# A change to a kernel

A Trainium2 kernel in raw Bass. Each change is traced through the code before it is run; then its result is given, and at the end why.

## The inputs

From the reference program:

~~~python
D_MODEL = 1024
BATCH = 1
SEQ = 512
DEPTH = 2
DEC_BATCH = 8
DEC_SEQ = 16
PAST_LEN = 128
CHUNK = 64
EPS = 1e-6
BRANCHES = 4
A_HEADS = 8
A_KV_HEADS = 2
A_GROUP = A_HEADS // A_KV_HEADS
A_HEAD_DIM = 64
WINDOW = 128
A_WIN_CHUNKS = WINDOW // CHUNK
A_SCALE = A_HEAD_DIM ** -0.5
N_BUCKETS = 32
MAX_DISTANCE = 128
POOL_WINDOWS = (2, 4, 8, 16)
POOL_GROUPS = 4
POOL_GROUP_DIM = 128
POOL_WIDTH = POOL_GROUPS * POOL_GROUP_DIM
POOL_HIST = max(POOL_WINDOWS) - 1
C_HEADS = 8
C_Q_RANK = 256
C_KV_RANK = 128
C_NOPE_DIM = 64
C_ROPE_DIM = 32
C_V_DIM = 64
C_SCALE = (C_NOPE_DIM + C_ROPE_DIM) ** -0.5
ROPE_BASE = 10000.0
Q_BLOCK = 128
CONV_WIDTH = 512
CONV_K = 31
D_FF = -(-8 * D_MODEL // (3 * 256)) * 256
IN_SIZES = (A_HEADS * A_HEAD_DIM, A_KV_HEADS * A_HEAD_DIM, A_KV_HEADS * A_HEAD_DIM, POOL_WIDTH,
            C_Q_RANK, C_KV_RANK, C_ROPE_DIM, 2 * CONV_WIDTH, BRANCHES * D_MODEL)
IN_COLS = sum(IN_SIZES)
kernel_name = 'hybrid_streaming_encoder_step'
~~~

The reference program's inputs, by name, type and shape:

~~~text
x_prompt: float32 [1, 512, 1024]
x_sample: float32 [8, 16, 1024]
cache_mla_ckv: float32 [2, 8, 128, 128]
cache_mla_kpe: float32 [2, 8, 128, 32]
cache_swa_k: float32 [2, 8, 128, 2, 64]
cache_swa_v: float32 [2, 8, 128, 2, 64]
state_pool: float32 [2, 8, 15, 512]
state_conv: float32 [2, 8, 30, 512]
norm_mix: float32 [2, 1024]
norm_ffn: float32 [2, 1024]
norm_final: float32 [1024]
w_in: float32 [2, 1024, 6816]
swa_sinks: float32 [2, 8]
rel_bias: float32 [32, 8]
w_o_a: float32 [2, 512, 1024]
w_pool: float32 [2, 4, 128, 128]
pool_scale: float32 [2, 512]
w_o_b: float32 [2, 512, 1024]
c_q_norm: float32 [2, 256]
w_uq: float32 [2, 256, 768]
c_kv_norm: float32 [2, 128]
w_uk: float32 [2, 128, 512]
w_uv: float32 [2, 128, 512]
w_o_c: float32 [2, 512, 1024]
conv_w: float32 [2, 31, 512]
conv_b: float32 [2, 512]
conv_ln_g: float32 [2, 512]
conv_ln_b: float32 [2, 512]
w_o_d: float32 [2, 512, 1024]
w_out: float32 [2, 1024, 1024]
w_ff_gate: float32 [2, 1024, 2816]
w_ff_up: float32 [2, 1024, 2816]
w_ff_down: float32 [2, 2816, 1024]
~~~

## The kernel

This version passes the check below. Parts that the changes do not touch are left out, as marked.

~~~python
import math
from contextlib import ExitStack
import concourse.bass as bass
import numpy as np
from concourse import mybir
F32 = mybir.dt.float32
F32R = mybir.dt.float32r
ACT = mybir.ActivationFunctionType
ALU = mybir.AluOpType
AX = mybir.AxisListType
P = 128
L = 2
DM = 1024
KT = DM // P
NP = 512
NB, NQ = 8, 16
NS = NB * NQ
T = NP + NS
# ... lines 19 to 28 left out
TAPS = 31
CH, PH = TAPS - 1, 15
# ... lines 31 to 34 left out
UW = DM
HW = UW // 2
RING = 5
RAW_UNITS = (4, 3)
UNIT_ORDER = (0, 1, 2, 3, 8, 9, 4, 5, 6, 7) + tuple(range(10, 22))
PLACE = {u: n for n, u in enumerate(UNIT_ORDER)}
BIG = float(2.0 ** 100)
V_GMIX, V_GFFN, V_CQN, V_CKVN, V_PSC, V_CB, V_LNG, V_LNB, V_CW, V_SNKP, V_SNKS, NVEC = (
    0, 8, 16, 18, 19, 23, 27, 31, 35, 159, 163, 164)
A_UNITS = 22
M_PAIRS = 4 * KT
CB = 4 * NH + NB
UNITS = A_UNITS + 2 * M_PAIRS + KT
# ... lines 48 to 101 left out
SPLIT_PAIRS = (2, 3, 4, 5, 6, 7)
# ... lines 103 to 112 left out
class Quad:
    def __init__(self, kind, n, index, nk, pair=None, out=None, pairs=None):
        self.kind, self.n, self.index, self.nk = kind, n, index, nk
        self.pair, self.out, self.pairs = pair, out, pairs
        self.g = self.units = 0
        self.before = self.after = None
def _ff_operands():
    ops, loads, quads, units = [], [], [], []
    pool = dve = 0
    def add(load, start, cols, by_pool, summed=None, quad=None):
# ... lines 123 to 130 left out
    def unit(tiles):
        loads.append(Load(tiles, 1))
        units.append(len(ops))
        first = min(4, (tiles + 1) // 2) if tiles < 6 else 4
        add(len(loads) - 1, 0, first * P, True)
        add(len(loads) - 1, first * P, (tiles - first) * P, True)
    def quad(q):
# ... lines 138 to 140 left out
        for i, (load, start, summed) in enumerate(((a, 0, None), (a + 1, HW, F_SUM3), (a, 0, F_SUM2), (a + 1, 0, None),
                                                   (a, HW, F_SUM1), (a + 1, 0, F_SUM4), (a + 1, HW, None))):
            add(load, start, cols, i in POOL_OPS[q.kind], summed, q)
# ... lines 144 to 146 left out
    last, units_since = None, len(units)
    for step in FF_FLOW:
        new = []
        if step[0] in ("gate", "up"):
            new.append(Quad(step[0], len(ops), q, 4, pair=step[1]))
            q += 1
        elif step[0] == "downs":
            for i in range(KT // 2):
                new.append(Quad("down", len(ops) + 7 * i, d, len(step[1]), out=i, pairs=step[1]))
# ... lines 156 to 160 left out
        for v in new:
            v.g, v.before, v.units = len(quads), last, units_since
            if last is not None and not units_since:
                last.after = v
            last, units_since = v, 0
# ... lines 166 to 169 left out
GATE_UP = {(v.pair, v.kind): v for v in FF_QUADS if v.kind != "down"}
DOWNS = {(v.pairs, v.out): v for v in FF_QUADS if v.kind == "down"}
# ... lines 172 to 175 left out
    def __init__(self, sem, per_layer, credit=0):
        self.sem, self.per, self.credit = sem, per_layer, credit
    def at(self, layer, k):
        return layer * self.per + (k + self.credit)
def encoder(nc, io):
    ctx = ExitStack()
    with ctx:
# ... lines 183 to 187 left out
        at = 0
        h_hi, at = sb("h_hi", [P, KT, T], F32R, at)
        h_lo, at = sb("h_lo", [P, KT, T], F32R, at)
        w_raw, w_hi, w_lo = [None] * 2, [None] * 2, [None] * 2
        raw, t_sum = [None] * 4, [None] * 4
        for s in range(2):
            w_raw[s], at = sb(f"w_raw{s}", [P, UW], F32, at)
            raw[s] = w_raw[s]
        for s in range(2):
            w_hi[s], at = sb(f"w_hi{s}", [P, UW], F32R, at)
            w_lo[s], at = sb(f"w_lo{s}", [P, UW], F32R, at)
            if s == 0:
                raw[2], _ = sb("w_raw2", [P, UW], F32, at - 2 * UW * 4)
                raw[3], _ = sb("w_raw3", [P, UW], F32, at - UW * 4)
            else:
                t_sum[F_SUM3], _ = sb("w_sum3", [P, HW], F32, at - 2 * UW * 4)
                t_sum[F_SUM2], _ = sb("w_sum2", [P, HW], F32, at - 2 * UW * 4 + HW * 4)
                t_sum[F_SUM4], _ = sb("w_sum4", [P, HW], F32, at - UW * 4)
        x, at = sb("x", [P, KT, T], F32, at)
        ident, at = sb("ident", [P, P], F32, at)
        ones, at = sb("ones", [P, P], F32, at)
        dup, at = sb("dup", [64, P], F32, at)
        cs, at = sb("cos_sin", [P, T], F32, at)
        bias_p_at = at
        bias_p, at = sb("bias_prompt", [P, 4, P], F32, at)
        bias_s, at = sb("bias_sample", [P, SKEYS], F32, at)
        vec, at = sb("vec", [P, NVEC], F32, at)
        gfin, at = sb("gain_final", [P, KT], F32, at)
        gmix, at = sb("gain_mix", [P, L * KT], F32, at)
        pinv, at = sb("pool_first", [P, 4, 16], F32, at)
        eps, at = sb("eps", [P, 1], F32, at)
        unused, at = sb("unused", [P, 1], F32, at)
        rcol, at = sb("rstd_tokens", [P, T // P], F32, at)
        sg, at = sb("gate", [P, T], F32, at)
        t2a, at = sb("prod0", [P, T], F32, at)
        t2b, at = sb("prod1", [P, T], F32, at)
        t2 = [t2a, t2b]
        sq_at = at
        sq0, at = sb("square0", [P, T], F32, at)
        sq1, at = sb("square1", [P, T], F32, at)
        sq = [sq0, sq1]
        rstd_at = at
        rstd, at = sb("rstd", [P, T], F32, at)
        ff_at = at
        wuq, at = sb("w_uq", [P, 2, NH * P], F32, at)
        wuk, at = sb("w_uk", [P, NH, P], F32, at)
        wuv, at = sb("w_uv", [P, NH * 64], F32, at)
        wpl_at = at
        wpl, at = sb("w_pool", [P, 4, P], F32, at)
        kTs_at = at
        kTs, at = sb("k_sample", [P, NB, SKEYS], F32, at)
        Vs_at = at
        Vs, at = sb("v_sample", [SKEYS, NB, P], F32, at)
        ccT, at = sb("ckv_cache_t", [P, NB, PAST], F32, at)
        cct, at = sb("ckv_cache_tok", [P, NB, P], F32, at)
        kpc, at = sb("kpe_cache", [P, NB, PAST], F32, at)
        ntk, at = sb("ckv_new_tok", [P, NB, P], F32, at)
# ... lines 245 to 248 left out
        cvs, oe = sb("conv_sample", [P, 4, NB, CH + NQ], F32, oe)
# ... lines 250 to 281 left out
        oTs, _ = sb("o_latent_sample", [P, NH, NS], F32, cq_at)
# ... lines 283 to 285 left out
        pw0p, pw1p, pws, pld = sq0, sq1, t2b, [t2a, sg]
        pw0s = pws[:, 0:NB * (PH + NQ)].rearrange("p (b t) -> p b t", b=NB)
        pw1s = pws[:, NB * (PH + NQ):2 * NB * (PH + NQ)].rearrange("p (b t) -> p b t", b=NB)
        S, PT = [sq0, sq1], [t2b, rstd]
# ... lines 290 to 318 left out
        gb, fb = [sg, t2a], [t2b, sq1]
# ... lines 320 to 349 left out
        def signal(name, per, credit=0):
            return Signal(sem(name), per, credit)
# ... lines 352 to 379 left out
        glu1 = sem("second_glu")
        hi_ready = signal("h_high", 3 * KT)
        h_ready = signal("h_split", 3 * KT, 1)
        vec_loaded = signal("vec_loaded", 16)
        bias_loaded = signal("bias_loaded", 16 * (2 + NH))
        wts_loaded = signal("small_weights_loaded", 64)
        cache_loaded = signal("caches_loaded", 80)
# ... lines 387 to 393 stand in the diff
        pool_step = signal("pool_step", 32)
        pooled = signal("pooled", 4)
        ckv_ready = signal("ckv_ready", 1)
        cq_ready = signal("cq_ready", 2)
        kpe_rot = signal("kpe_rotated", 1)
        pads = signal("pads_zeroed", 3)
        wukt_loaded = signal("w_uk_t_loaded", 16)
# ... lines 401 to 457 left out
        def pool_out_s(g):
            return pbs[:, g, :, :].rearrange("p b t -> p (b t)")[:, 0:NS]
        def window_out(t):
            return qT[:, 0:4 * NP].rearrange("p (n t q) -> p n t q", t=4, q=64)[:, :, t, :]
        def window_out_s(t):
            return oc[:, t * NS:(t + 1) * NS]
# ... lines 464 to 472 left out
        def heads(ap):
            return ap.rearrange("p (h q) -> p h q", q=NQ)
# ... lines 475 to 490 left out
        def block_count(pair, name, order):
            return len(order) * SPLIT_PAIRS.index(pair) + order.index(name) + 1
# ... lines 493 to 496 left out
        def read_unit(eng, l, u):
            eng.wait_ge(g_free[u % 2].sem, g_free[u % 2].at(l, 2 * (u // 2) + 2))
        @block.sync
        def _(eng):
# ... lines 501 to 509 left out
            for l in range(L):
# ... lines 511 to 514 left out
                eng.dma_start(vec[:, :], one("vec")).then_inc(vec_loaded.sem, 16)
                def unit(index, s, src, width):
                    eng.wait_ge(w_split.sem, w_split.at(l, index * 2 - 2))
# ... lines 518 to 520 left out
                for s in range(2 if l else 0):
                    unit(s, s, layer_of(io["ws_in"], l * A_UNITS + s), UW)
# ... lines 523 to 527 left out
                with eng.Fori(1, A_UNITS // 2) as i:
                    for s in range(2):
                        unit(i * 2 + s, s, layer_of(io["ws_in"], l * A_UNITS + i * 2 + s), UW)
# ... lines 531 to 535 left out
                read_unit(eng, l, 16)
                read_unit(eng, l, 17)
# ... lines 538 to 541 left out
                eng.dma_start(one("o_v_s")[:, :, PAST - NQ:PAST], heads(vT[:, NP:T])).then_inc(kv_out.sem, 16)
                eng.dma_start(one("o_k_s")[:, :, 0:PAST - NQ], one("k_full")[:, :, NQ:PAST]).then_inc(outs.sem, 16)
                eng.dma_start(one("o_v_s")[:, :, 0:PAST - NQ], one("v_full")[:, :, NQ:PAST]).then_inc(outs.sem, 16)
                with eng.Fori(0, KT // 2) as i:
                    for s in range(2):
                        unit(i * 2 + (A_UNITS + s), s, layer_of(io["ws_gate"], l * M_PAIRS + i * 2 + s), UW)
                with eng.Fori(0, KT // 2) as i:
                    for s in range(2):
                        unit(i * 2 + (A_UNITS + KT + s), s, layer_of(io["ws_proj"], l * M_PAIRS + i * 2 + s), 4 * P)
                def merge_units(first, last):
                    with eng.Fori(first, last) as i:
                        unit(i * 2 + A_UNITS, 0, layer_of(io["ws_gate"], l * M_PAIRS + i), UW)
                        unit(i * 2 + (A_UNITS + 1), 1, layer_of(io["ws_proj"], l * M_PAIRS + i), 4 * P)
# ... lines 555 to 558 left out
                with eng.Fori(0, KT // 2) as i:
                    for s in range(2):
                        unit(i * 2 + (A_UNITS + 2 * M_PAIRS + s), s,
                             layer_of(io["ws_out"], l * KT + i * 2 + s), UW)
                full, down, narrow = l * N_FULL, l * N_DOWN3, l * KT
                last = l * KT
                for r, load in enumerate(FF_LOADS):
# ... lines 566 to 574 left out
                    if width == UW:
# ... lines 576 to 582 left out
                    else:
                        dst, src, last = raw[r % 4][:, 0:width], layer_of(io["ws_fd"], last), last + 1
# ... lines 585 to 590 left out
        def _(eng):
            eng.sem_inc(w_split.sem, w_split.credit)
            eng.sem_inc(lo_pool.sem, lo_pool.credit)
            for l in range(L):
                def split(pair, s, width):
                    eng.wait_ge(w_loaded[s].sem, w_loaded[s].at(l, pair * 16 + 16))
                    for part, cols in enumerate(parts(width)):
                        done = unit_done if part else part_done
                        eng.wait_ge(done.sem, done.at(l, pair * 2 + (s - 1)))
                        eng.sem_inc(passed["pool"], 1)
                        eng.tensor_copy(w_hi[s][:, cols], w_raw[s][:, cols]).then_inc(w_high.sem, 1)
                        eng.wait_ge(w_high.sem, w_high.at(l, pair * 4 + (2 * s + part + 1)))
                        eng.tensor_tensor(w_lo[s][:, cols], w_raw[s][:, cols],
                                          w_hi[s][:, cols].bitcast(F32), ALU.subtract).then_inc(w_split.sem, 1)
                def pairs(first, count, w0, w1):
# ... lines 606 to 612 stand in the diff
                pairs(A_UNITS // 2 + M_PAIRS, KT // 2, UW, UW)
                for n, op in enumerate(FF_OPS):
                    if op.pool:
                        src, hi, lo = ff_operand(n)
                        eng.wait_ge(op_high.sem, op_high.at(l, n + 1))
                        eng.tensor_tensor(lo, src, hi.bitcast(F32), ALU.subtract).then_inc(lo_pool.sem, 1)
        @block.tensor
        def _(eng):
# ... lines 621 to 630 left out
            def product(l, unit, dst, s, k, kk, hi, lo, first=True, last=True):
# ... lines 632 to 634 left out
                for part, (w, r) in enumerate(((wh, hi), (wh, lo), (wl, hi))):
                    for hf, cols in halves:
                        mm = eng.matmul(dst[:, hf, 0:HALF], w, r[k][:, cols] if r in (xu_hi, xu_lo) else r[:, k, cols],
                                        start=first and k == 0 and part == 0,
                                        stop=last and k == kk - 1 and part == 2)
# ... lines 640 to 643 left out
            def products(l, unit, dst, s, kk, hi, lo, first=True, last=True, ready=None):
                for k in range(kk):
                    if ready:
                        ready(k)
                    product(l, unit, dst, s, k, kk, hi, lo, first, last)
# ... lines 649 to 654 left out
            def spread_factor(l, a):
                for g, first, last in spreads:
                    eng.wait_ge(spread_ready.sem, spread_ready.at(l, 2 * a + g + 1))
                    bank = fill(l, ("norm", a, g))
                    eng.matmul(bank[:, 0:(last - first) * P], ones[:, :], t2b[:, first * P:last * P],
# ... lines 660 to 664 left out
            for l in range(L):
# ... lines 666 to 686 left out
                with eng.Fori(3, A_UNITS // 2) as i:
# ... lines 688 to 690 left out
                def merge_tiles(n, first, last):
                    unit = n * 2 + A_UNITS
                    for t in range(first, last):
                        if t % KT == 0:
                            psum(t // KT, n + A_UNITS // 2)
# ... lines 696 to 703 left out
                def first_gate(m, first=0, last=KT):
                    if first == 0:
                        psum(m % 2, A_UNITS // 2 + m // 2)
                    for t in range(first, last):
                        product(l, A_UNITS + m, G[m % 2], m % 2, t, KT, h_hi, h_lo)
                def first_projection(m):
                    psum(m % 2, A_UNITS // 2 + KT // 2 + m // 2)
                    for t in range(4):
                        if m == 0:
                            eng.wait_ge(o_split.sem, o_split.at(l, t + 1))
                        product(l, A_UNITS + KT + m, G[m % 2], m % 2, t, 4, o_hi, o_lo)
# ... lines 715 to 728 left out
                def pool(g):
                    eng.wait_ge(pooled.sem, pooled.at(l, g + 1))
                    for hf, cols in halves:
                        bank = fill(l, ("pool", g, hf))
                        eng.matmul(bank[:, 0:HALF], wpl[:, g, :], pld[g % 2][:, cols], start=True, stop=True)\
                           .then_inc(side.sem, 1)
# ... lines 735 to 740 stand in the diff
                lnv = sq_tiles(0, 4)
                colsum("lnv", lnv, 0, 0)
                colsum("lnv", lnv, 1, 0)
                first_gate(1, 0, 2)
                colsum("lnv", lnv, 2, 0)
                first_gate(1, 2, 4)
# ... lines 747 to 781 left out
                read_unit(eng, l, 17)
# ... lines 783 to 837 left out
                read_unit(eng, l, 20)
                read_unit(eng, l, 21)
# ... lines 840 to 879 left out
                def sample_queries(h):
                    bank = fill(l, ("Cl", h))
                    eng.matmul(heads(bank[:, 0:NS]), wuk[:, h, :], qps[:, :, h, :], start=True, stop=True)\
# ... lines 883 to 1003 left out
                with eng.Fori(1, KT) as m:
                    unit = m * 2 + (A_UNITS + 6 * KT)
                    psum(0, m + (A_UNITS // 2 + 3 * KT))
                    products(l, unit, G[0], 0, KT, h_hi, h_lo)
                    psum(1, m + (A_UNITS // 2 + 3 * KT))
                    products(l, unit + 1, G[1], 1, 4, o_hi, o_lo)
                u0, p0 = A_UNITS + 2 * M_PAIRS, A_UNITS // 2 + M_PAIRS
# ... lines 1011 to 1013 left out
                def weights(n):
                    op = FF_OPS[n]
                    split = lo_pool if op.pool else lo_dve
                    eng.wait_ge(split.sem, split.at(l, op.count))
# ... lines 1018 to 1035 left out
                def block_product(v, i, dst, name, fresh):
                    tiles, wh, wl = weights(v.n + i)
                    for k in range(tiles):
                        if v.kind == "down":
                            hi, lo = f_hi[v.pairs[k], name][:, :], f_lo[v.pairs[k], name][:, :]
                            if v.out == 0:
                                eng.wait_ge(block_split.sem, block_split.at(l, block_count(v.pairs[k], name, LOWS)))
# ... lines 1043 to 1051 left out
                def quad(v):
# ... lines 1053 to 1055 left out
                    elif b.kind == "gate":
                        eng.wait_ge(gate_act.sem, gate_act.at(l, 2 * b.index + 1))
                    elif b.kind == "up":
                        eng.wait_ge(up_first.sem, up_first.at(l, b.index // 2 + 1))
                    else:
                        eng.wait_ge(x_add.sem, x_add.at(l, 6 * b.index + 3))
# ... lines 1062 to 1064 left out
                    elif b.kind == "down":
                        eng.wait_ge(x_add.sem, x_add.at(l, 6 * b.index + 1))
                    elif b.kind == "up":
                        eng.wait_ge(up_second.sem, up_second.at(l, b.index // 2 + 1))
                    else:
                        eng.wait_ge(p_sum.sem, p_sum.at(l, 2 * b.index + 1))
# ... lines 1071 to 1088 left out
                for step in FF_FLOW:
                    if step[0] in ("gate", "up"):
                        last = GATE_UP[step[1], step[0]]
                        quad(last)
# ... lines 1093 to 1095 left out
                    else:
                        first = step[1]
                        for m in range(KT):
                            if m == 2:
                                eng.wait_ge(up_first.sem, up_first.at(l, last.index // 2 + 1))
                                eng.wait_ge(ff_value.sem, ff_value.at(l, 2 * last.pair + 2))
                            if m == 1:
                                eng.wait_ge(p_copy.sem, p_copy.at(l, 5 * last.g + 4))
                                eng.wait_ge(up_second.sem, up_second.at(l, last.index // 2 + 1))
# ... lines 1105 to 1116 left out
        def _(eng):
# ... lines 1118 to 1132 left out
            def row_factor(l, a):
# ... lines 1134 to 1136 left out
                for g, first, last in spreads:
                    bank = filled(eng, l, ("norm", a, g))
                    eng.activation(rstd[:, first * P:last * P], bank[:, 0:(last - first) * P], ACT.Copy)\
# ... lines 1140 to 1163 left out
            for l in range(L):
# ... lines 1165 to 1168 left out
                eng.dma_start(cvs[:, :, :, :].rearrange("p g b t -> p (g b) t"), layer_of(io["conv_hist"], l))\
                   .then_inc(conv_hist.sem, 16)
                for k in range(KT):
                    h_high(l, k)
                if l:
                    read_unit(eng, l, 0)
# ... lines 1175 to 1193 left out
                read_unit(eng, l, 2)
                eng.activation(gate1, gate1, ACT.Sigmoid).then_inc(gate1_done.sem, 1)
                def pool_copy(i):
                    g, free = take(PLACE[8 + i])
                    eng.activation(pbp[:, i, PH:PH + HALF], g[:, 0, 0:HALF], ACT.Copy).then_inc(free, 1)
                    eng.activation(pbp[:, i, PH + HALF:PH + NP], g[:, 1, 0:PT1], ACT.Copy)
                    eng.activation(pbs[:, i, :, PH:PH + NQ], heads(g[:, 1, PT1:HALF]), ACT.Copy).then_inc(free, 1)
# ... lines 1201 to 1203 left out
                for i in range(2, 4):
                    g, free = take(PLACE[2 * i])
                    if i == 2:
                        eng.wait_ge(glu0.sem, glu0.at(l, 1))
                    else:
                        read_unit(eng, l, PLACE[2 * i - 1])
# ... lines 1210 to 1213 left out
                read_unit(eng, l, PLACE[7])
                out = lambda name: layer_of(io[name], l)
                eng.dma_start(out("o_conv_p"), cvp[:, :, NP:NP + CH]).then_inc(hist_out.sem, 16)
                eng.dma_start(out("o_conv_s"), cvs[:, :, :, :].rearrange("p g b t -> p (g b) t"))\
                   .then_inc(hist_out.sem, 16)
                read_unit(eng, l, 10)
                read_unit(eng, l, 11)
# ... lines 1221 to 1237 left out
                eng.activation(kTs[:, :, 64:SKEYS], heads(g[:, 1, PT1:HALF]), ACT.Copy).then_inc(free, 1)
                copy_unit(17, vT)
                for t in range(4):
# ... lines 1241 to 1246 left out
                    eng.activation(qs, heads(g[:, 1, PT1:HALF]), ACT.Copy).then_inc(free, 1)
                def merge_gate(n):
                    eng.wait_ge(unit_done.sem, unit_done.at(l, n * 2 + (A_UNITS + 1)))
                    eng.wait_ge(g_free[1].sem, g_free[1].at(l, n * 2 + A_UNITS))
                    for hf, cols in halves:
                        eng.activation(sg[:, cols], G[0][:, hf, 0:HALF], ACT.Sigmoid).then_inc(g_free[0].sem, 1)
                def branch_high(br, prompt, sample):
                    eng.wait_ge(unit_done.sem, unit_done.at(l, A_UNITS + 2 * KT * br))
                    for t in range(4):
                        eng.activation(as_part(br, o_hi[:, t, 0:NP]), prompt(t), ACT.Copy)
                        eng.activation(o_hi[:, t, NP:T], sample(t), ACT.Copy).then_inc(o_high.sem, 1)
                def first_gate(m):
                    eng.wait_ge(unit_done.sem, unit_done.at(l, A_UNITS + m + 1))
# ... lines 1260 to 1262 left out
                def pool(g):
                    gain = vec[:, V_PSC + g:V_PSC + g + 1]
# ... lines 1265 to 1286 left out
                read_unit(eng, l, 12)
                square(4, ckvT[:, :], 3)
                stds(l, lambda hf: ("lnv", hf), 4 * P)
                read_unit(eng, l, 14)
                read_unit(eng, l, 15)
# ... lines 1292 to 1294 left out
                for t in range(4):
                    eng.wait_ge(ln_scaled.sem, ln_scaled.at(l, t + 1))
                    eng.activation(y[:, t, :], y[:, t, :], ACT.Silu, bias=vec[:, V_LNB + t:V_LNB + t + 1])\
# ... lines 1298 to 1380 left out
                def sample_queries(h):
                    bank = filled(eng, l, ("Cl", h))
                    eng.activation(qls[:, :, h, :], heads(bank[:, 0:NS]), ACT.Copy).then_inc(freed(("Cl", h)), 1)
# ... lines 1384 to 1405 left out
                def s_out(b):
                    bank = filled(eng, l, ("Sv", b))
                    eng.activation(oTs[:, :, NQ * b:NQ * b + NQ], heads(bank[:, 0:P]), ACT.Copy)\
                       .then_inc(freed(("Sv", b)), 1)
                def prompt_high(t):
                    if t == 0:
                        evacuated(eng, l, ("Cv", NH - 2))
                        evacuated(eng, l, ("Cv", NH - 1))
                        eng.wait_ge(unit_done.sem, unit_done.at(l, A_UNITS + 2 * KT * BRANCH_C))
# ... lines 1415 to 1452 left out
                for k in range(KT):
                    x_added(k, A_UNITS // 2 + M_PAIRS)
                    square_x(l, 0, k)
                    eng.activation(hu_hi[:, k, :], x[:, k, :], ACT.Copy, scale=vec[:, V_GFFN + k:V_GFFN + k + 1])\
# ... lines 1457 to 1525 left out
                def quad(v):
                    n, b, gate = v.n, v.before, v.kind == "gate"
                    split = v.kind == "up" and v.pair in SPLIT_PAIRS
                    follows = b is not None and not v.units and b.kind == "up" and b.pair in SPLIT_PAIRS
                    def done(i):
                        eng.wait_ge(op_done.sem, op_done.at(l, n + i + 1))
                    done(0)
# ... lines 1533 to 1541 left out
                    done(1)
                    if b is not None and b.kind == "down":
                        eng.wait_ge(x_add.sem, x_add.at(l, 6 * b.index + 5))
                    elif b is not None and b.kind == "up":
                        eng.wait_ge(ff_value.sem, ff_value.at(l, 2 * b.pair + 1))
                    elif b is not None:
                        eng.wait_ge(p_sum.sem, p_sum.at(l, 2 * b.index + 2))
                    copied(QW, QZ)
                    cast(n + 6)
                    done(2)
                    if b is not None and b.kind == "down":
                        eng.wait_ge(x_add.sem, x_add.at(l, 6 * b.index + 6))
# ... lines 1554 to 1558 left out
                    done(3)
# ... lines 1560 to 1565 left out
                    done(4)
                    copied(QV, u4)
                    cast(n + 9)
                    if split:
                        block_high_made(v.pair, A11)
                    done(5)
                    if gate:
                        eng.wait_ge(p_sum.sem, p_sum.at(l, 2 * v.index + 1))
                        silu_block(gb[1][:, hi_half], gb[1][:, hi_half])
                    cast(n + 10)
                    if split:
                        block_high_made(v.pair, A22)
                    done(6)
                    if gate:
                        silu_block(QV, gb[1][:, lo_half])
                        eng.wait_ge(p_sum.sem, p_sum.at(l, 2 * v.index + 2))
                        silu_block(gb[0][:, hi_half], gb[0][:, hi_half])
                    cast(n + 11)
                    if split and v.after is None:
                        for name in (A12, S3, S1, S2, S4):
                            block_high_made(v.pair, name)
                    elif v.kind == "up" and not split:
# ... lines 1588 to 1590 left out
                for step in FF_FLOW:
                    if step[0] in ("gate", "up"):
                        quad(GATE_UP[step[1], step[0]])
                        continue
                    if step[0] == "downs":
                        for i in range(KT // 2):
                            quad(DOWNS[step[1], i])
                        continue
# ... lines 1599 to 1616 left out
        def _(eng):
# ... lines 1618 to 1631 left out
            def row_factor(l, a):
# ... lines 1633 to 1635 left out
                for g, first, last in spreads:
                    n = last - first
                    eng.tensor_tensor(t2b[:, first * P:last * P].rearrange("p (j t) -> p j t", j=n),
                                      ident[:, :].unsqueeze(1).to_broadcast([P, n, P]),
                                      rcol[:, first:last].unsqueeze(2).to_broadcast([P, n, P]), ALU.mult)\
# ... lines 1641 to 1647 left out
            def hu_low(l, k):
                eng.wait_ge(hi_ready.sem, hi_ready.at(l, 2 * KT + k + 1))
                eng.scalar_tensor_tensor(hu_lo[:, k, :], x[:, k, :], vec[:, V_GFFN + k:V_GFFN + k + 1],
# ... lines 1651 to 1655 left out
            def add_square(l, a, k):
# ... lines 1657 to 1661 left out
                eng.tensor_tensor(ssum[:, :], sq[0][:, :] if k == 1 else ssum[:, :], sq[k % 2][:, :], ALU.add)\
# ... lines 1663 to 1666 left out
            for k in range(1, KT):
# ... lines 1668 to 1670 left out
                eng.tensor_tensor(ssum[:, :], first_sq[0][:, :] if k == 1 else ssum[:, :], first_sq[k][:, :], ALU.add)\
                   .then_inc(sq_added.sem, 1)
            for l in range(L):
# ... lines 1674 to 1679 left out
                for k in range(KT):
# ... lines 1681 to 1687 left out
                    if l == 0:
                        if k == 0:
                            first_out(1, value0)
                        elif k == 1:
                            read_unit(eng, l, 0)
# ... lines 1693 to 1705 left out
                eng.wait_ge(vec_loaded.sem, vec_loaded.at(l, 16))
# ... lines 1707 to 1709 left out
                def glu(i):
                    if i == 0:
                        read_unit(eng, l, 1)
                        eng.wait_ge(gate0.sem, gate0.at(l, 1))
                        eng.wait_ge(conv_hist.sem, conv_hist.at(l, 16))
                        eng.tensor_tensor(cvp[:, 0, CH:CH + NP], sg[:, 0:NP], value0[:, 0:NP], ALU.mult)
                        eng.tensor_tensor(cvs[:, 0, :, CH:CH + NQ], heads(sg[:, NP:T]), heads(value0[:, NP:T]), ALU.mult)\
                           .then_inc(glu0.sem, 1)
                        return
                    if i == 1:
                        eng.wait_ge(gate1_done.sem, gate1_done.at(l, 1))
                        if l == 0:
                            read_unit(eng, l, 3)
                            eng.tensor_tensor(cvp[:, 1, CH:CH + NP], gate1[:, 0:NP], value1[:, 0:NP], ALU.mult)
                            eng.tensor_tensor(cvs[:, 1, :, CH:CH + NQ], heads(gate1[:, NP:T]), heads(value1[:, NP:T]),
                                              ALU.mult).then_inc(glu1, 1)
                            return
                    eng.wait_ge(unit_done.sem, unit_done.at(l, PLACE[2 * i + 1] + 1))
                    read_unit(eng, l, PLACE[2 * i])
                    g, gate = G[1], gate1 if i == 1 else sg
                    eng.tensor_tensor(cvp[:, i, CH:CH + HALF], gate[:, 0:HALF], g[:, 0, 0:HALF], ALU.mult)\
                       .then_inc(g_free[1].sem, 1)
                    eng.tensor_tensor(cvp[:, i, CH + HALF:CH + NP], gate[:, HALF:NP], g[:, 1, 0:PT1], ALU.mult)
                    eng.tensor_tensor(cvs[:, i, :, CH:CH + NQ], heads(gate[:, NP:T]), heads(g[:, 1, PT1:HALF]), ALU.mult)\
                       .then_inc(g_free[1].sem, 1)
# ... lines 1735 to 1743 stand in the diff
                        else:
# ... lines 1745 to 1751 stand in the diff
                                    eng.wait_ge(glu1, 1)
                                elif i:
                                    read_unit(eng, l, PLACE[2 * i + 1])
# ... lines 1755 to 1768 stand in the diff
                        ins = eng.scalar_tensor_tensor(dst, src, w, acc, ALU.mult, ALU.add)
                        if not sample:
                            ins.then_inc(freed(("conv", i)), 1)
                        elif i == 3:
                            ins.then_inc(freed("convs"), 1)
# ... lines 1774 to 1780 stand in the diff
                        eng.memset(pbp[:, :, 0:PH], 0.0).then_inc(hist_zeroed.sem, 1)
                        eng.memset(ntk[:, :, :], 0.0).then_inc(pads.sem, 1)
                        eng.memset(kT[64:128, 0, :], 0.0).then_inc(pads.sem, 1)
                        eng.memset(kT[0:64, 1, :], 0.0).then_inc(pads.sem, 1)
                for u in range(8, 12):
                    read_unit(eng, l, PLACE[u])
                eng.wait_ge(hist_zeroed.sem, hist_zeroed.at(l, 2))
                eng.wait_ge(pool_hist.sem, pool_hist.at(l, 16))
                def pool(g):
                    step = sum(2 * (k + 1) + 3 for k in range(g))
                    src, res = (pbp[:, g, :], pbs[:, g, :, :]), pld[g % 2]
                    for lev in range(g + 1):
# ... lines 1793 to 1796 left out
                        eng.tensor_tensor(dst[0][:, first:PH + NP], src[0][:, first:PH + NP], src[0][:, first - sh:PH + NP - sh],
                                          ALU.add).then_inc(pool_step.sem, 1)
                        eng.tensor_tensor(dst[1][:, :, first:], src[1][:, :, first:],
                                          src[1][:, :, first - sh:PH + NQ - sh], ALU.add).then_inc(pool_step.sem, 1)
# ... lines 1801 to 1808 left out
                    eng.scalar_tensor_tensor(heads(res[:, NP:T]), src[1][:, :, PH:PH + NQ], w, pbs[:, g, :, PH:PH + NQ],
                                             ALU.mult, ALU.subtract).then_inc(pool_step.sem, 1)
                    step += 2
                    eng.wait_ge(pool_step.sem, pool_step.at(l, step))
                    eng.tensor_tensor(res[:, 0:16], src[0][:, PH:PH + 16], pinv[:, g, :], ALU.mult)\
                       .then_inc(pool_step.sem, 1)
                    step += 1
                    eng.wait_ge(pool_step.sem, pool_step.at(l, step))
                    eng.tensor_tensor(res[:, 0:16], res[:, 0:16], pbp[:, g, PH:PH + 16], ALU.subtract)\
                       .then_inc(pooled.sem, 1)
                pool(0)
                pool(1)
                for t in range(4):
                    for hf, cols in halves:
                        bank = filled(eng, l, ("lnm", hf))
                        ins = eng.scalar_tensor_tensor(y[:, t, cols], bank[:, 0:HALF], -1.0 / (4 * P), y[:, t, cols],
                                                       ALU.mult, ALU.add)
                        if t == 3:
                            ins.then_inc(freed(("lnm", hf)), 1)
                        elif hf:
                            ins.then_inc(ln_centred.sem, 1)
                read_unit(eng, l, 13)
                eng.tensor_tensor(kper[:, :], kper[:, :], cs[0:64, :], ALU.mult).then_inc(kpe_rot.sem, 1)
                scaled(l, 1, lambda hf: ("lnv", hf))
                for t in range(4):
                    eng.scalar_tensor_tensor(y[:, t, :], y[:, t, :], vec[:, V_LNG + t:V_LNG + t + 1], rstd[:, :],
                                             ALU.mult, ALU.mult).then_inc(ln_scaled.sem, 1)
                def branch_low(br, prompt, sample):
                    for t in range(4):
# ... lines 1838 to 1840 left out
                        eng.tensor_tensor(o_lo[:, t, NP:T], sample(t), o_hi[:, t, NP:T].bitcast(F32), ALU.subtract)\
                           .then_inc(o_split.sem, 1)
                def merge(n, m):
                    eng.wait_ge(unit_done.sem, unit_done.at(l, n * 2 + (A_UNITS + 2)))
                    eng.wait_ge(g_free[0].sem, g_free[0].at(l, n * 2 + (A_UNITS + 2)))
                    eng.wait_ge(merged.sem, merged.at(l, n))
                    acc = macc[:, bass.ds(m, 1), :].rearrange("p a t -> p (a t)")
# ... lines 1848 to 1850 left out
                    eng.wait_ge(g_free[1].sem, g_free[1].at(l, n * 2 + (A_UNITS + 2)))
                    eng.tensor_tensor(acc, acc, t2[0][:, :], ALU.add).then_inc(merged.sem, 1)
# ... lines 1853 to 1857 left out
                eng.scalar_tensor_tensor(ckvT[:, :], ckvT[:, :], vec[:, V_CKVN:V_CKVN + 1], rstd[:, :],
                                         ALU.mult, ALU.mult).then_inc(ckv_ready.sem, 1)
                scaled(l, 3, lambda hf: ("cqn", hf))
                for t in range(2):
                    eng.scalar_tensor_tensor(cq[:, t, :], cq[:, t, :], vec[:, V_CQN + t:V_CQN + t + 1], rstd[:, :],
# ... lines 1863 to 1865 left out
                def first_merge(m):
                    eng.wait_ge(unit_done.sem, unit_done.at(l, A_UNITS + KT + m + 1))
# ... lines 1868 to 1870 left out
                    eng.wait_ge(g_free[m % 2].sem, g_free[m % 2].at(l, 2 * (A_UNITS // 2 + KT // 2 + m // 2) + 2))
                    eng.sem_inc(merged.sem, 1)
                def a_front(j):
# ... lines 1874 to 1876 left out
                    if j < 8:
                        bias, scale = bias_p[:, :, P - w:P], A_SCALE
                        sink = vec[:, V_SNKP:V_SNKP + 4]
                    else:
                        bias, scale = bias_s[:, :].unsqueeze(1).to_broadcast([P, 4, w]), A_SCALE
                        sink = vec[:, V_SNKS:V_SNKS + 1].to_broadcast([P, 4])
                    k = 6 * j
                    mx, sd = stat(j, 0), stat(j, 4)
                    eng.scalar_tensor_tensor(s, bank, scale, bias, ALU.mult, ALU.add).then_inc(freed(("As", j)), 1)
# ... lines 1886 to 1897 left out
                def a_back(j):
# ... lines 1899 to 1902 left out
                    eng.tensor_reduce(dn, s, AX.X, ALU.add).then_inc(a_step.sem, 1)
                    eng.wait_ge(a_step.sem, a_step.at(l, bk(j) + 1))
                    eng.wait_ge(a_esink.sem, a_esink.at(l, j + 1))
                    eng.tensor_tensor(dn, dn, es, ALU.add).then_inc(a_step.sem, 1)
# ... lines 1907 to 1953 left out
                def queries(h, hf):
# ... lines 1955 to 1960 left out
                    eng.tensor_tensor(qps[:, :, h, :], heads(bank[:, PT1:HALF]), heads(cs[:, NP:T]), ALU.mult)\
# ... lines 1962 to 1993 left out
                def add_to_x(unit, m):
                    eng.wait_ge(unit_done.sem, unit_done.at(l, unit + 1))
                    for hf, cols in halves:
                        eng.tensor_tensor(x[:, m, cols], G[m % 2][:, hf, 0:HALF], x[:, m, cols], ALU.add)\
                           .then_inc(g_free[m % 2].sem, 1)
                for m in range(KT):
                    eng.wait_ge(x_back[m // 4].sem, x_back[m // 4].at(l, 16))
                    add_to_x(A_UNITS + 2 * M_PAIRS + m, m)
# ... lines 2002 to 2006 left out
                def weight_sums(v, fourth):
# ... lines 2008 to 2027 left out
                    eng.tensor_tensor(t2_, t3, b11, ALU.add).then_inc(t_made.sem, 1)
# ... lines 2029 to 2057 left out
                def act_block(dst, k0, cols):
                    for k in range(4):
                        eng.scalar_tensor_tensor(dst[:, k, :], x[:, k0 + k, cols],
                                                 vec[:, V_GFFN + k0 + k:V_GFFN + k0 + k + 1], rstd[:, cols],
# ... lines 2062 to 2078 left out
                act_sum(af[S1][:, :, :], late[:, :, :], af[A22][:, :, :], ALU.add, 13)
# ... lines 2080 to 2100 left out
                def summed(src, other, dst):
                    eng.tensor_tensor(dst, src, other, ALU.add).then_inc(p_sum.sem, 1)
                def block_summed(pair, name):
# ... lines 2104 to 2108 left out
                    elif name == S1:
                        eng.wait_ge(up_second.sem, up_second.at(l, pair - PLAIN + 1))
                        left, right, op = fb[0][:, hi_half], fb[1][:, hi_half], ALU.add
# ... lines 2112 to 2133 left out
                def quad(v):
                    n, q, pair, up, b = v.n, v.index, v.pair, v.kind == "up", v.before
                    split = up and pair in SPLIT_PAIRS
                    follows = b is not None and not v.units and b.kind == "up" and b.pair in SPLIT_PAIRS
                    def done(i):
# ... lines 2139 to 2151 left out
                    if up:
                        done(3)
# ... lines 2154 to 2172 left out
                    if split:
                        block_low(pair, A11)
                    done(5)
                    summed(QZ, u2, QZ if up else gb[0][:, hi_half])
                    if up:
# ... lines 2178 to 2180 left out
                        done(6)
# ... lines 2182 to 2186 left out
                    if split:
# ... lines 2188 to 2196 left out
                def down_quad(v):
                    n, m, d = v.n, 2 * v.out, v.index
                    def added(src, tile, cols):
                        eng.tensor_tensor(x[:, tile, cols], src, x[:, tile, cols], ALU.add).then_inc(x_add.sem, 1)
                    def copied(k):
                        eng.wait_ge(p_copy.sem, p_copy.at(l, 5 * v.g + k))
                    def done(i):
# ... lines 2204 to 2211 left out
                    done(3)
# ... lines 2213 to 2218 left out
                    done(5)
# ... lines 2220 to 2222 left out
                    done(6)
                    added(QV, m + 1, lo_half)
                def add_down(u, m):
                    eng.wait_ge(op_done.sem, op_done.at(l, FF_UNITS[u] + 2))
                    for hf, cols in halves:
                        eng.tensor_tensor(x[:, m, cols], ff_bank(u)[hf], x[:, m, cols], ALU.add)\
                           .then_inc(g_free[u % 2].sem, 1)
                u = 4 * PLAIN
                for step in FF_FLOW:
                    if step[0] in ("gate", "up"):
                        quad(GATE_UP[step[1], step[0]])
                        continue
                    if step[0] == "downs":
                        for i in range(KT // 2):
                            down_quad(DOWNS[step[1], i])
                        continue
# ... lines 2239 to 2280 left out
def lay_out(d):
# ... lines 2282 to 2301 left out
    order = (3, 1, 0, 2)
# ... lines 2303 to 2307 left out
    def down_block(pairs, block, m):
        return cat([down_t[:, m, :, P * (2 * p + block):P * (2 * p + block + 1)] for p in pairs], 2)
    ff = [t[:, j] for j in range(2 * PLAIN) for t in (gate_t, up_t)]
    fs, fq, fd = [], [], []
    for step in FF_FLOW:
        if step[0] in ("gate", "up"):
# ... lines 2314 to 2326 left out
    vec = cat([cols(d["norm_mix"]), cols(d["norm_ffn"]), cols(d["c_q_norm"]), cols(d["c_kv_norm"]),
               cols(d["pool_scale"]), cols(d["conv_b"]), cols(d["conv_ln_g"]), cols(d["conv_ln_b"]),
               d["conv_w"].reshape(L, TAPS, 4, P).transpose(0, 3, 2, 1).reshape(L, P, 4 * TAPS),
               snk_p, np.repeat(snk, NQ, axis=1)[:, :, None]], 2)
    xs = cat([d["x_prompt"].reshape(NP, DM), d["x_sample"].reshape(NS, DM)], 0)
# ... lines 2332 to 2337 left out
    out = {
        "x": xs.reshape(T, KT, P).transpose(2, 1, 0),
        "ws_in": np.stack([u[n] for n in UNIT_ORDER], 1).reshape(L * A_UNITS, P, UW),
        "ws_gate": cat([tiles(gate[:, :, DM * g:DM * g + DM]) for g in order], 1).reshape(L * M_PAIRS, P, UW),
        "ws_proj": cat([tiles(p) for p in proj], 1).reshape(L * M_PAIRS, P, 4 * P),
        "ws_out": tiles(d["w_out"]).reshape(L * KT, P, UW),
        "ws_ff": np.stack(ff, 1).reshape(L * N_FULL, P, UW),
# ... lines 2345 to 2352 left out
        "vec": vec,
# ... lines 2354 to 2360 left out
        "conv_hist": room(d["state_conv"].reshape(L, NB, CH, 4, P).transpose(0, 4, 3, 1, 2)),
# ... lines 2362 to 2369 left out
def kernel(**inputs):
# ... lines 2371 to 2374 left out
    io = {k: nc.dram_tensor(f"in_{k}", v.shape, F32, kind="ExternalInput").ap() for k, v in arrays.items()}
    for k, shape in OUTPUTS.items():
        io[k] = nc.dram_tensor(k, shape, F32, kind="ExternalOutput").ap()
    io["rel_scr"] = nc.dram_tensor("rel_scr", (NH, CHUNK, RELW), F32, kind="Internal").ap()
    io["x_park"] = nc.dram_tensor("x_park", (P, KT, T), F32, kind="Internal").ap()
# ... lines 2380 to 2394 left out
~~~

## The check

Each version is built for the chip and then run in the instruction-level simulator with its race detector on. The run must end, and the outputs must be finite and agree with the reference within bounds. A version can fail by a data race, a semaphore race, a deadlock, NaN or inf, wrong values, a read of memory that it has not written, or a refusal by the build. The simulator fills memory that was never written with NaN and refuses most reads of bytes that still belong to an earlier tile.

## Change 1, to the kernel above

~~~diff
--- before.py
+++ after.py
@@ -387,7 +387,8 @@
         conv_hist = signal("conv_hist_loaded", 16)
         pool_hist = signal("pool_hist_loaded", 16)
         hist_zeroed = signal("hist_zeroed", 2)
-        conv_step = signal("conv_step", 8 * (TAPS - 1))
+        conv_step = signal("conv_step", 7 * (TAPS - 1))
+        conv_pool = signal("conv_step_gpsimd", TAPS)
         ln_centred = signal("ln_centred", 3)
         ln_scaled = signal("ln_scaled", 4)
         silu_done = signal("ln_silu", 4)
@@ -606,7 +607,25 @@
                     with eng.Fori(0, count) as i:
                         split(i + first, 0, w0)
                         split(i + first, 1, w1)
-                pairs(0, A_UNITS // 2, UW, UW)
+                pairs(0, 5, UW, UW)
+                def sample_taps(first, last):
+                    acc = heads(y[:, 2, NP:T])
+                    for tap in range(first, min(last, TAPS)):
+                        src = cvs[:, 2, :, tap:tap + NQ]
+                        w = vec[:, V_CW + TAPS * 2 + tap:V_CW + TAPS * 2 + tap + 1]
+                        if tap == 0:
+                            eng.wait_ge(conv_hist.sem, conv_hist.at(l, 16))
+                            eng.wait_ge(vec_loaded.sem, vec_loaded.at(l, 16))
+                            read_unit(eng, l, PLACE[5])
+                            eng.tensor_scalar(acc, src, w, vec[:, V_CB + 2:V_CB + 3], ALU.mult, ALU.add)\
+                               .then_inc(conv_pool.sem, 1)
+                            continue
+                        eng.wait_ge(conv_pool.sem, conv_pool.at(l, tap))
+                        eng.scalar_tensor_tensor(acc, src, w, acc, ALU.mult, ALU.add).then_inc(conv_pool.sem, 1)
+                for pair in range(5, A_UNITS // 2):
+                    for s in range(2):
+                        split(pair, s, UW)
+                        sample_taps(6 * (pair - 5) + 3 * s, 6 * (pair - 5) + 3 * s + 3)
                 pairs(A_UNITS // 2, KT // 2, UW, UW)
                 pairs(A_UNITS // 2 + KT // 2, KT // 2, 4 * P, 4 * P)
                 pairs(A_UNITS // 2 + KT, M_PAIRS - KT, UW, 4 * P)
@@ -735,6 +754,7 @@
                 first_gate(0, 0, 2)
                 evacuated(eng, l, ("conv", 3))
                 evacuated(eng, l, "convs")
+                eng.wait_ge(conv_pool.sem, conv_pool.at(l, TAPS))
                 for n in range(4):
                     colsum("lnm", [y[:, t, :] for t in range(4)], n)
                 first_gate(0, 2, KT)
@@ -1735,9 +1755,11 @@
                 def refill(l, name):
                     _, bank, k = BANK[name]
                     eng.wait_ge(b_free[bank].sem, b_free[bank].at(l, k))
+                order = [(i, tap, sample) for i in range(2) for tap in range(TAPS) for sample in range(2)]
+                order += [op for tap in range(TAPS) for op in ((2, tap, 0), (3, tap, 0), (3, tap, 1))]
+                steps = [op for op in order if op[1] < TAPS - 1]
                 def conv(first, last):
-                    for n in range(first, last):
-                        i, tap, sample = n // (2 * TAPS), n % (2 * TAPS) // 2, n % 2
+                    for i, tap, sample in order[first:last]:
                         if sample:
                             acc, src = heads(B[5][:, NS * i:NS * i + NS]), cvs[:, i, :, tap:tap + NQ]
                             dst = heads(y[:, i, NP:T])
@@ -1745,7 +1767,6 @@
                             acc, src = B[6 + i % 2][:, 0:NP], cvp[:, i, tap:tap + NP]
                             dst = y[:, i, 0:NP]
                         w = vec[:, V_CW + TAPS * i + tap:V_CW + TAPS * i + tap + 1]
-                        step = 2 * (TAPS - 1) * i + 2 * tap + sample
                         if tap == 0:
                             if not sample:
                                 if i == 1 and l == 0:
@@ -1755,14 +1776,14 @@
                                 else:
                                     eng.wait_ge(glu0.sem, glu0.at(l, 1))
                                 refill(l, ("conv", i))
-                            if n == 0:
+                            if (i, sample) == (0, 0):
                                 eng.wait_ge(hist_zeroed.sem, hist_zeroed.at(l, 1))
                                 eng.wait_ge(conv_hist.sem, conv_hist.at(l, 16))
                                 refill(l, "convs")
                             eng.tensor_scalar(acc, src, w, vec[:, V_CB + i:V_CB + i + 1], ALU.mult, ALU.add)\
                                .then_inc(conv_step.sem, 1)
                             continue
-                        eng.wait_ge(conv_step.sem, conv_step.at(l, step - 1))
+                        eng.wait_ge(conv_step.sem, conv_step.at(l, steps.index((i, tap - 1, sample)) + 1))
                         if tap < TAPS - 1:
                             eng.scalar_tensor_tensor(acc, src, w, acc, ALU.mult, ALU.add).then_inc(conv_step.sem, 1)
                             continue
@@ -1774,7 +1795,7 @@
                 done = 0
                 for i in range(4):
                     glu(i)
-                    last = done + (6, 30, 24)[i] if i < 3 else 8 * TAPS
+                    last = done + (6, 30, 24)[i] if i < 3 else 7 * TAPS
                     conv(done, last)
                     done = last
                     if i == 1:
~~~

### Trace

1. The hunks in order.
- Signals: `conv_step` goes from 8*30 to 7*30 = 210 per layer; a new semaphore `conv_pool` has 31 per layer.
- Pool queue: `pairs(0, 11)` becomes `pairs(0, 5)` plus an unrolled loop over pairs 5..10, with `sample_taps` between splits. It touches `y[:, 2, NP:T]`, `cvs[:, 2]`, `vec`.
- Tensor queue: one wait on `conv_pool` at 31 before the "lnm" column sums.
- Vector queue: lists `order` and `steps` replace the arithmetic on n; the sample half of group 2 disappears; groups 2 and 3 interleave; PSUM banks 5, 6, 7.
- The final bound goes from 8*TAPS to 7*TAPS.

2. Length of `order`. Groups 0 and 1 give 2*31*2 = 124 entries. The second list gives 31*3 = 93. The sum is 217 = 7*31, the new bound. The calls are conv(0,6), conv(6,36), conv(36,60), conv(60,217). The first entry of group 1 is number 62 and of group 2 number 124, so both follow `glu(3)`. Every group finds its GLU already issued.

3. `conv_step` counts. An increment goes out for every tap below 30: 7 streams * 30 = 210, matching the new period. The wait is `steps.index((i, tap - 1, sample)) + 1`. First trip: (0,1,0) looks up (0,0,0), index 0, and waits for 1. Middle: (2,1,0) looks up (2,0,0), index 120 since groups 0 and 1 hold 2*60 steps, and waits for 121; two later steps, (3,0,0) and (3,0,1), are 122 and 123. Last: (3,30,1) looks up (3,29,1), index 209, and waits for 210. Each lookup names the increment of the accumulator's own last writer, already issued on the same queue. The read-after-write needs that semaphore, as the Trainium skill on VectorE says the pipeline drain does not make it safe; the wait is present. For layer 1 the base is 210, with no drift.

4. Could interleaving groups 2 and 3 mix accumulators? Group 2 uses `B[6 + 0]`, group 3 uses `B[6 + 1]`, samples use `B[5]` columns NS*i. Group 3 prompt starts before group 2 is freed, but bank 7 was released by (1,30,0), entry 122, before entry 124. `refill` for bank 6 needs (0,30,0), entry 60. Both refills are met by earlier entries of the same queue. The condition `(i, sample) == (0, 0)` under `tap == 0` selects only entry 0, so "convs" is refilled once. No bank is shared.

5. Final taps run (2,30,0), (3,30,0), (3,30,1). `freed("convs")` hangs on `i == 3` with sample, still the last vector write to y. The tensor queue waits on ("conv", 3) and "convs", covering every vector write of y, group 2's prompt columns included.

6. Pool tap ranges. Pair 5 gives 0..2 and 3..5; pair 7 gives 12..14 and 15..17; pair 9 gives 24..26 and 27..29; pair 10 with s=0 gives only tap 30, and with s=1 range(33, 31) is empty. All 31 taps run once, with 31 increments. Tap k waits for `conv_pool.at(l, k)`: tap 1 for 1, tap 30 for 30. Each waits for its predecessor's completion.

7. Does Pool read finished inputs? `PLACE[5]` is 7, so `read_unit` waits on g_free[1] at 2*3+2 = 8. G[1] serves units 1, 3, 5, 7 with two increments each. The eighth is the then_inc on `eng.tensor_tensor(cvs[:, i, :, CH:CH + NQ], ...)` in `glu(2)`, the write that makes the new sample columns. Unit 9 cannot add earlier, since its product needs G[1] free. History columns 0..29 come with `conv_hist.at(l, 16)`, the full DMA count, and weights and bias with `vec_loaded`. Tap 30 reads columns 30..45, in range for CH + NQ = 46.

8. Can Pool's wait for unit 7 deadlock? It stands after the split of unit 10. Units 0..9 are already split, so the tensor queue can produce unit 7. `glu(2)` needs entries 0..35 of the convolution, which need no later split. ACT evacuates units 4, 5 and 6 with no need of unit 11. Pool is released, then finishes its remaining taps without other outside waits than split ones. The tensor wait for 31 comes after `first_gate(0, 0, 2)`, which uses unit 22. Its split follows the taps on Pool, and weights 10..21 are split between the taps. No cycle appears.

9. Unrolled splits: `split(pair, s, UW)` waits at `pair * 16 + 16`, `pair * 2 + (s - 1)` and `pair * 4 + (2 * s + part + 1)`, the same values that the loop register gave. Increments on `w_high`, `w_split` and `passed["pool"]` keep their numbers: 22 units still split.

10. Who else touches `y[:, 2, NP:T]`? The vector queue no longer writes its convolution there. Column sums wait for 31. The centring write follows `filled(... ("lnm", hf))`, produced by the tensor engine after that wait; squares and SiLU follow centring. All later access is ordered.

11. Is writing y earlier a hazard? Formerly that slice was first written at tap 30 of group 2; Pool now writes it from tap 0, and y may overlay other buffers. The address lines are left out. What is ordered: g_free[1] at 8 follows `glu(1)` on the vector queue, so `value0`, `value1` and `gate1` are consumed. In layer 1 it follows unit 7's product, hence all earlier feed-forward matmuls, since the Trainium skill states that matmuls complete in program order. An overlay still live after `glu(2)` is not shown.

12. Are later writes into `cvs` and `vec` safe against Pool's reads? The next layer's conv history load and `glu` follow layer 0's normalisation, which follows the `conv_pool` wait. A same-layer overlay of `cvs` guarded only by vector work is not in the printed lines.

13. Legality: all Pool operands are fp32 in SBUF with at most two free dimensions and [P, 1] scalars; none lies in PSUM, which the skill forbids to GpSimd. Each core works on its own partitions and every tap waits anyway. Accumulating in fp32 SBUF instead of PSUM changes rounding at most. Space does not grow, apart from one semaphore.

14. Weighing: counts, waits and order all close on the printed lines. The riskiest new access is Pool's early write of `y[:, 2, NP:T]`, closed at its front by `read_unit(eng, l, PLACE[5])` and at its back by `conv_pool.at(l, TAPS)` on the tensor queue. The remaining doubt is an unseen overlay of y or `cvs`. A pass is the forecast.

Verdict before the run: it passes the check (chance of passing: 83 in 100).

### Result

The version was refused by the build.

~~~text
ValueError: I-1230: Engine Pool is invalid for TensorScalarPtr instruction. Must be DVE. A scalar_tensor_tensor runs only on the Vector engine (DVE), and the compiler refuses the program. Use nc.vector.scalar_tensor_tensor
  line 2401, in kernel: encoder(nc, io)
  line 591, in encoder: @block.gpsimd
  line 628, in _: sample_taps(6 * (pair - 5) + 3 * s, 6 * (pair - 5) + 3 * s + 3)
  line 624, in sample_taps: eng.scalar_tensor_tensor(acc, src, w, acc, ALU.mult, ALU.add).then_inc(conv_pool.sem, 1)
~~~

## Trying a fix

The message says that the Pool queue cannot hold a `scalar_tensor_tensor`; that instruction runs only on the Vector engine. Change 1 moved the group 2 sample taps to `@block.gpsimd` and kept the Vector form. In `sample_taps`, tap 0 issues `tensor_scalar` and continues; tap 1 reaches `eng.scalar_tensor_tensor(acc, src, w, acc, ALU.mult, ALU.add)` and is refused. No other printed Pool line uses that form. The repair can form source times weight and add it to `acc` with `tensor_tensor`, which Pool already uses. It needs 128 scratch columns. `rstd[:, NP:T]` serves: its normalisation readers likely feed the products before unit 7, and its next printed use follows the "lnm" sums. Tap 0 makes one increment and each of 30 taps makes two, so the count becomes 61.

~~~diff
--- before.py
+++ after.py
@@ -389,5 +389,5 @@
         hist_zeroed = signal("hist_zeroed", 2)
         conv_step = signal("conv_step", 7 * (TAPS - 1))
-        conv_pool = signal("conv_step_gpsimd", TAPS)
+        conv_pool = signal("conv_step_gpsimd", 2 * TAPS - 1)
         ln_centred = signal("ln_centred", 3)
         ln_scaled = signal("ln_scaled", 4)
@@ -621,6 +621,10 @@
                                .then_inc(conv_pool.sem, 1)
                             continue
-                        eng.wait_ge(conv_pool.sem, conv_pool.at(l, tap))
-                        eng.scalar_tensor_tensor(acc, src, w, acc, ALU.mult, ALU.add).then_inc(conv_pool.sem, 1)
+                        scaled_src = heads(rstd[:, NP:T])
+                        eng.wait_ge(conv_pool.sem, conv_pool.at(l, 2 * tap - 1))
+                        eng.tensor_tensor(scaled_src, src, w.unsqueeze(2).to_broadcast([P, NB, NQ]), ALU.mult)\
+                           .then_inc(conv_pool.sem, 1)
+                        eng.wait_ge(conv_pool.sem, conv_pool.at(l, 2 * tap))
+                        eng.tensor_tensor(acc, acc, scaled_src, ALU.add).then_inc(conv_pool.sem, 1)
                 for pair in range(5, A_UNITS // 2):
                     for s in range(2):
@@ -755,5 +759,5 @@
                 evacuated(eng, l, ("conv", 3))
                 evacuated(eng, l, "convs")
-                eng.wait_ge(conv_pool.sem, conv_pool.at(l, TAPS))
+                eng.wait_ge(conv_pool.sem, conv_pool.at(l, 2 * TAPS - 1))
                 for n in range(4):
                     colsum("lnm", [y[:, t, :] for t in range(4)], n)
~~~

Every later tap now uses only `tensor_tensor` on Pool. The multiply waits for the previous add at 2*tap - 1, and the add waits for the multiply at 2*tap; tap 30 ends at 61, the new period and the tensor wait. The scratch adds no space. Risks are a left-out overlay at `rstd_at` or under `y`, the double broadcast of `w`, and a later refusal of the tap 0 `tensor_scalar`. The visible order makes a pass more likely than not. Chance of passing: 70 in 100.

The patched version passed the check.

The run confirms that Pool takes the `tensor_tensor` pair with the broadcast weight and that the counts to 61 close in the simulator; the version was not run on a chip. The patch cures the fault and keeps the overlap. No printed line calls for the same mend. That `rstd[:, NP:T]` is free rested on a guess at left-out lines; the run found no conflict, and no hunk was tested alone.

## Why change 1 failed

The case turns on a rule that the build's message supplies: `scalar_tensor_tensor` is an instruction of the Vector engine alone.

In the starting kernel, sample taps 1 to 30 of group 2 used the same kind of instruction, but the Vector engine issued them: taps 1 to 29 with `.then_inc(conv_step.sem, 1)` and tap 30 as `ins = eng.scalar_tensor_tensor(dst, src, w, acc, ALU.mult, ALU.add)`. That placement protected them.

On a chip. The build refuses this version, so no program exists and nothing reaches a chip.

The trace in hindsight. Step 13 went wrong. It began "Legality: all Pool operands are fp32 in SBUF with at most two free dimensions and [P, 1] scalars" and went on to PSUM and rounding. It tested dtype, memory, shape and core ownership, and assumed from these that Pool accepts the instruction itself. The engine of `scalar_tensor_tensor` was not asked about.

The printed code gave a warning though not the rule: before the change, the printed Pool block issues only `tensor_copy` and `tensor_tensor` as compute, while every printed `scalar_tensor_tensor` stands in the Vector block. The diff thus brought two instruction kinds new to the printed Pool code, `tensor_scalar` and `scalar_tensor_tensor`. The build got past the first and refused the second.

Step 14 carried the gap forward by ranking an unseen overlay as the remaining doubt. Recounted for the refused version, the numbers hold: 217 entries, 210 `conv_step` increments, 31 `conv_pool` increments, and the `g_free[1]` wait at 8. The orders of steps 7 to 12 could not be tested by a build that stopped. The patched version keeps the early write of `y[:, 2, NP:T]` that step 11 weighed, and it passed.

To carry over. When a change moves work from the Vector queue to the Pool queue, check each instruction kind against what Pool accepts, separately from its operands; `scalar_tensor_tensor` is refused there.
